# A change to a kernel

A Trainium2 kernel in Tile for eight cores. Each change is traced through the code before it is run; then its result is given, and at the end why.

## The inputs

From the reference program:

~~~python
D_MODEL = 1024
BATCH = 1
SEQ = 256
DEPTH = 2
CHUNK = 64
Q_BLOCK = 128
EPS = 1e-6
ROPE_BASE = 10000.0
RET_HEADS = 4
RET_DK = 128
RET_DV = 256
RET_QK = RET_HEADS * RET_DK
RET_V = RET_HEADS * RET_DV
LRU_WIDTH = D_MODEL
LRU_BLOCKS = 8
LRU_BW = LRU_WIDTH // LRU_BLOCKS
CONV_W = 4
LRU_C = 8.0
FOX_HEADS = 8
FOX_DH = 128
FOX_W = FOX_HEADS * FOX_DH
D_FF = 4 * D_MODEL
N_BRANCH = 3
SPLITS = (RET_QK, RET_QK, RET_V, RET_V, LRU_WIDTH, LRU_WIDTH, FOX_W, FOX_W, FOX_W, FOX_HEADS, N_BRANCH * D_MODEL)
D_IN = 2 * RET_QK + 2 * RET_V + 2 * LRU_WIDTH + 3 * FOX_W + FOX_HEADS + N_BRANCH * D_MODEL
kernel_name = 'chunk_causal_hybrid_retention_rglru_fox_block'
_drawn_inputs = setup_float32
def setup_float32(seed: int = 0) -> dict:
    key = jax.random.key(0)
    ks = jax.random.split(key, 28)
    f32 = jnp.float32
    L, D = DEPTH, D_MODEL
    def nrm(k, shape, scale):
        return jax.random.normal(k, shape, f32) * scale
    a0 = jax.random.uniform(ks[14], (L, LRU_WIDTH), f32, 0.9, 0.999)
    s = a0 ** (1.0 / LRU_C)
    lam = jnp.log(s) - jnp.log1p(-s)
    return {
        'x': nrm(ks[0], (BATCH, SEQ, D), 1.0),
        'c': nrm(ks[1], (BATCH, D), 1.0),
        'ada_w': nrm(ks[2], (L, D, 6 * D), D ** -0.5),
        'ada_b': nrm(ks[3], (L, 6 * D), 0.02),
        'norm_pre_mix': 1.0 + nrm(ks[4], (L, D), 0.05),
        'norm_post_mix': 1.0 + nrm(ks[5], (L, D), 0.05),
        'norm_pre_mlp': 1.0 + nrm(ks[6], (L, D), 0.05),
        'norm_post_mlp': 1.0 + nrm(ks[7], (L, D), 0.05),
        'w_in': nrm(ks[8], (L, D, D_IN), D ** -0.5),
        'conv_w': nrm(ks[9], (L, CONV_W, LRU_WIDTH), CONV_W ** -0.5),
        'conv_b': nrm(ks[10], (L, LRU_WIDTH), 0.02),
        'lru_w_a': nrm(ks[11], (L, LRU_BLOCKS, LRU_BW, LRU_BW), LRU_BW ** -0.5),
        'lru_b_a': nrm(ks[12], (L, LRU_WIDTH), 0.02),
        'lru_w_x': nrm(ks[13], (L, LRU_BLOCKS, LRU_BW, LRU_BW), LRU_BW ** -0.5),
        'lru_b_x': nrm(ks[15], (L, LRU_WIDTH), 0.02),
        'lru_lambda': lam,
        'fox_b_f': jax.random.uniform(ks[16], (L, FOX_HEADS), f32, 1.0, 5.0),
        'ret_w_o': nrm(ks[17], (L, RET_V, D), RET_V ** -0.5),
        'lru_w_o': nrm(ks[18], (L, LRU_WIDTH, D), LRU_WIDTH ** -0.5),
        'fox_w_o': nrm(ks[19], (L, FOX_W, D), FOX_W ** -0.5),
        'w_out': nrm(ks[20], (L, D, D), D ** -0.5),
        'mlp_w1': nrm(ks[21], (L, D, D_FF), D ** -0.5),
        'mlp_w2': nrm(ks[22], (L, D_FF, D), D_FF ** -0.5),
    }
def setup_float32(seed=0):
    import zlib
    import numpy as np
    out = dict(_drawn_inputs(seed))
    spreads = {}
    factors = {'conv_b': 3.109, 'lru_b_a': 34.473, 'lru_b_x': 8.0}
    for name, (base, spread) in spreads.items():
        noise = np.random.default_rng([zlib.crc32(name.encode()), seed]).standard_normal(out[name].shape)
        drawn = base * np.exp(spread * noise) if base else spread * noise
        out[name] = jnp.asarray(drawn.astype(out[name].dtype))
    for name, factor in factors.items():
        out[name] = (out[name] * factor).astype(out[name].dtype)
    return out
def setup_inputs():
    return {k: jnp.asarray(v).astype(jnp.bfloat16) for k, v in setup_float32(0).items()}
~~~

## The kernel

This version passes the check below.

~~~python
import numpy as np
from concourse import mybir
import concourse.bass as bass
BF = mybir.dt.bfloat16
F32 = mybir.dt.float32
AF = mybir.ActivationFunctionType
ALU = mybir.AluOpType
AX = mybir.AxisListType
S, D, L, NCORE = 256, 1024, 2, 8
EPS = 1e-6
CLAMP = 40.0
GC = 2.0 * 0.7978845608028654
def input_shard_spec():
    return {}
def _bf16(a):
    import ml_dtypes
    return np.ascontiguousarray(a.astype(ml_dtypes.bfloat16))
def _consts():
    p = np.arange(128)
    ident = np.eye(128)
    rot = np.zeros((128, 128))
    for d in range(64):
        rot[d, d + 64] = -1.0
        rot[d + 64, d] = 1.0
    inv = (10000.0 ** (-np.arange(64, dtype=np.float32) / 64)).astype(np.float32)
    ang = np.arange(S, dtype=np.float32)[None, :] * inv[:, None]
    cos = np.concatenate([np.cos(ang)] * 2, axis=0)
    sin = np.concatenate([np.sin(ang)] * 2, axis=0)
    same = (p[:, None] // 8 == p[None, :] // 8).astype(np.float64)
    cb = np.concatenate([ident, rot.T, cos, sin, same / D], axis=1)
    t = np.arange(S)
    dec = np.zeros((8, 128, 386))
    for c in range(8):
        lg = np.log(1.0 - 2.0 ** (-5.0 - c // 2))
        dt = np.abs(t[:, None] - t[None, :])
        ok = (t[:, None] // 64) <= (t[None, :] // 64)
        m = np.where(ok, np.exp(dt * lg), 0.0) * 128 ** -0.5
        dec[c, :, :256] = m[:128]
        dec[c, :, 256:384] = m[128:, 128:]
        dec[c, :, 384 + c % 2] = 1.0
    return _bf16(cb), _bf16(dec.reshape(1024, 386))
def kernel(tc, ins, outs):
    nc = tc.nc
    cbn, decn = _consts()
    cb_d = nc.inline_tensor(cbn, name="c_bf")
    dec_d = nc.inline_tensor(decn, name="c_dec")
    sync, act, dve, pool_e, pe = nc.sync, nc.scalar, nc.vector, nc.gpsimd, nc.tensor
    groups = [list(range(NCORE))]
    with tc.sbuf_pool(name="sb", bufs=1) as sb, tc.psum_pool(name="ps", bufs=1) as pp:
        def T(shape, dt, name, tag=None, bufs=1):
            return sb.tile(shape, dt, name=name, tag=tag or name, bufs=bufs)
        def tmp(name, dt=F32, n=256):
            return T([128, n], dt, name, tag=f"tmp{n}{'f' if dt == F32 else 'b'}", bufs=9 if n == 256 else 8)
        def col(name, n=1):
            return T([128, n], F32, name, tag=f"col{n}", bufs=16)
        def big():
            return pp.tile([128, 512], F32, name="big", tag="big", bufs=4)
        def sm():
            return pp.tile([128, 512], F32, name="sm", tag="sm", bufs=2)
        zt = T([128, 512], BF, "zt")
        dve.memset(zt[:], 0.0)
        last = [None]
        def mm(*a, **k):
            last[0] = pe.matmul(*a, **k)
            return last[0]
        def spin(n, after=True):
            d = pp.tile([128, 512], F32, name="spin", tag="spin", bufs=1)
            if after:
                with tc.issue_after(last[0].ins):
                    for _ in range(n):
                        pe.matmul(d[:], zt[:, 0:128], zt[:], start=True, stop=True)
            else:
                for _ in range(n):
                    pe.matmul(d[:], zt[:, 0:128], zt[:], start=True, stop=True)
        def smb():
            return pp.tile([128, 1024], BF, name="smb", tag="sm", bufs=2)
        cb = T([128, 896], BF, "cb")
        xn_in = [T([128, D], BF, f"xin{t}") for t in range(2)]
        for t in range(2):
            act.dma_start(out=xn_in[t][:], in_=ins["x"][0][t * 128:(t + 1) * 128, :])
        sync.dma_start(out=cb[:, 0:128], in_=cb_d[:, 0:128])
        rowA = T([96, 128], BF, "rowA")
        pool_e.dma_start(out=rowA[:], in_=ins["ada_b"].rearrange("l (r p) -> (l r) p", p=128))
        rowB = T([80, 128], BF, "rowB")
        for i, nm in enumerate(("norm_pre_mix", "norm_post_mix", "norm_pre_mlp", "norm_post_mlp")):
            pool_e.dma_start(out=rowB[16 * i:16 * i + 16, :], in_=ins[nm].rearrange("l (r p) -> (l r) p", p=128))
        act.preload_act_table_set("natural_log_exp_and_others")
        pid = nc.sync.partition_id()
        pida = nc.gpsimd.partition_id()
        cf = T([128, 256], F32, "cf")
        selj = T([128, 8, 128], BF, "selj")
        dec = T([128, 386], BF, "dec")
        tom = T([128, 384], BF, "tom")
        ident, rotT, cos, sin = cb[:, 0:128], cb[:, 128:256], cb[:, 256:512], cb[:, 512:768]
        tri, ones, mask = (tom[:, i * 128:(i + 1) * 128] for i in range(3))
        triones = tom[:, 0:256]
        grp, identf = cf[:, 0:128], cf[:, 128:256]
        idpar = T([128, 2, 128], BF, "idpar")
        modrx = [T([128, 8, n], F32, f"modrx{i}") for i, n in enumerate((16, 16, 16, 16, 32))]
        hT = {i: [T([128, 128, 8], BF, f"hT{i}{t}") for t in range(2)] for i in (1, 2, 3)}
        yT = [[T([128, 8, 256], BF, f"yT{l}{b}") for b in range(3)] for l in range(L)]
        rx = [[T([128, D], BF, f"rx{i}{t}") for t in range(2)] for i in range(4)]
        fin = [T([128, 8, 128], BF, f"fin{t}") for t in range(2)]
        flat = lambda ls: [a for b in ls for a in b]
        shared = [t[:] for t in modrx + flat(hT.values()) + flat(yT) + flat(rx) + fin]
        hist = []
        def load(out, in_):
            i = sync.dma_start(out=out, in_=in_)
            if len(hist) >= 4:
                tc.add_manual_dep(i.ins, hist[-4].ins.name,
                                  mybir.DependencyInfo(mybir.DependencyClass.Sync, mybir.DependencyReason.DATA),
                                  reason="load depth")
            hist.append(i)
        c128 = pid * 128
        W, ada = {}, {}
        smr = T([16, 128], BF, "smr")
        bf = T([128, L], BF, "bf")
        xb = [T([128, 128], BF, f"xb{t}") for t in range(2)]
        pend = {}
        def later(g, fn):
            pend.setdefault(g, []).append(fn)
        def release(g, after=None):
            n0 = len(hist)
            for fn in pend.pop(g, ()):
                fn()
            if after is not None and len(hist) > n0:
                tc.add_manual_dep(hist[n0].ins, after.ins.name,
                                  mybir.DependencyInfo(mybir.DependencyClass.Sync, mybir.DependencyReason.DATA),
                                  reason="load group")
        def load_ada(l, ch):
            a = T([128, 2048], BF, f"ada{l}{ch}", tag="ada", bufs=3)
            for q in range(2):
                load(a[:, q * 1024:(q + 1) * 1024],
                     ins["ada_w"][l][bass.ds(pid * 128, 128), ch * 2048 + q * 1024:ch * 2048 + (q + 1) * 1024])
            ada[l, ch] = a
        small = sync.dma_start
        cT = T([128, 1], BF, "cT")
        small(out=cT[:], in_=ins["c"].rearrange("b (p o) -> (b p) o", o=1)[bass.ds(pid * 128, 128), :])
        load_ada(0, 0)
        def load_cols(l, nm, src, off, n=128):
            w = T([128, 8, n], BF, f"w{nm}{l}", tag=f"w{nm}")
            v = src.rearrange("(k p) n -> p k n", p=128)
            for q in range(2):
                load(w[:, 4 * q:4 * q + 4, :], v[:, 4 * q:4 * q + 4, bass.ds(off, n)])
            W[l, nm] = w
        def load_smalls():
            ad = pool_e.dma_start
            ad(out=smr[0:8, :], in_=ins["conv_w"].rearrange("l w c -> (l w) c")[:, bass.ds(pida * 128, 128)])
            for i, nm in enumerate(["conv_b", "lru_b_a", "lru_b_x", "lru_lambda"]):
                ad(out=smr[8 + 2 * i:10 + 2 * i, :], in_=ins[nm][:, bass.ds(pida * 128, 128)])
            for q in range(L):
                ad(out=bf[:, q:q + 1], in_=ins["fox_b_f"][q][bass.ds(pida, 1)].partition_broadcast(128))
        def load_consts():
            load(cb[:, 128:896], cb_d[:, 128:896])
            load(dec[:], dec_d[:][bass.ds(pid * 128, 128), :])
        def load_xb():
            for t in range(2):
                small(out=xb[t][:], in_=ins["x"][0].rearrange("s (j f) -> (s j) f", j=8)[bass.ds(pid * 128 + t * 1024, 128), :])
        win_off = {"lx": 3072, "fq": 5120, "fk": 6144, "ly": 4096, "rg": 2048, "g0": 8200, "g1": 9224, "g2": 10248}
        wo_nm = {"o0": "ret_w_o", "o1": "lru_w_o", "o2": "fox_w_o"}
        def load_one(l, nm):
            win = ins["w_in"][l]
            wv = win.rearrange("(k p) n -> p k n", p=128)
            if nm in win_off:
                load_cols(l, nm, win, pid * 128 + win_off[nm])
            elif nm in ("rq", "rk"):
                load_cols(l, nm, win, (pid // 2) * 128 + (512 if nm == "rk" else 0))
            elif nm in wo_nm:
                load_cols(l, nm, ins[wo_nm[nm]][l], pid * 128)
            elif nm == "a":
                wa = T([128, 2, 128], BF, f"wa{l}", tag="wa")
                for i, n_ in enumerate(["lru_w_a", "lru_w_x"]):
                    load(wa[:, i, :], ins[n_][l].rearrange("b i o -> (b i) o")[bass.ds(pid * 128, 128), :])
                W[l, "a"] = wa
            elif nm == "vf":
                W[l, "v"] = wvt = T([128, 8, 386], BF, f"wv{l}", tag="wv")
                load(wvt[:, :, 384:385], wv[:, :, bass.ds(pid + 8192, 1)])
            elif nm == "v":
                wvt = W[l, "v"]
                for q in range(2):
                    load(wvt[:, 4 * q:4 * q + 4, 0:128], wv[:, 4 * q:4 * q + 4, bass.ds(pid * 128 + 7168, 128)])
                for q in range(2):
                    load(wvt[:, 4 * q:4 * q + 4, 128:384], wv[:, 4 * q:4 * q + 4, bass.ds((pid // 2) * 256 + 1024, 256)])
            elif nm == "out":
                wo = T([128, D], BF, f"wout{l}", tag="wout")
                load(wo[:], ins["w_out"][l][bass.ds(pid * 128, 128), :])
                W[l, "out"] = wo
            elif nm in ("1a", "1b"):
                if nm == "1a":
                    W[l, "1"] = T([128, 8, 512], BF, f"w1{l}", tag="w1")
                for q in ((0, 1) if nm == "1a" else (2, 3)):
                    load(W[l, "1"][:, 2 * q:2 * q + 2, :], ins["mlp_w1"][l].rearrange("(k p) n -> p k n", p=128)[:, 2 * q:2 * q + 2, bass.ds(pid * 512, 512)])
            elif nm == "2":
                w2 = T([128, 4, D], BF, f"w2{l}", tag="w2")
                for q in range(4):
                    load(w2[:, q, :], ins["mlp_w2"][l][bass.ds(pid * 512 + q * 128, 128), :])
                W[l, "2"] = w2
            else:
                load_ada(l, int(nm[-1]))
        def queue(g, l, nms):
            for nm in nms.split():
                later(g, lambda nm=nm: load_one(l, nm))
        queue("start", 0, "lx fq fk a vf v")
        later("start", load_consts)
        queue("start", 0, "rq rk rg ly g2 g0 ada1 g1 o2 o0 o1 out ada2")
        later("start", load_xb)
        queue("start", 0, "1a")
        queue("mix", 0, "1b 2")
        queue("up", 1, "ada0 lx fq fk")
        queue("down0", 1, "a vf")
        queue("down1", 1, "v rq")
        queue("h0", 1, "rk")
        queue("next", 1, "ly rg g2 g0 ada1 ada2 g1 o2 o0 o1 out")
        queue("mix1", 1, "1a 1b 2")
        release("start")
        epst = T([128, 1], F32, "epst")
        dve.memset(epst[:], EPS)
        c40 = T([128, 1], F32, "c40")
        dve.memset(c40[:], CLAMP)
        tiny = T([128, 1], F32, "tiny")
        dve.memset(tiny[:], 1e-18)
        def sigm(dst, z, n):
            act.activation(dst, z, AF.Exp, scale=-1.0)
            act.activation(dst, dst, AF.Ln, bias=1.0)
            act.activation(dst, dst, AF.Exp, scale=-1.0)
        E0 = mybir.EngineType
        order0 = tc.manual_schedule(engines={E0.PE, E0.Activation, E0.DVE})
        order0.__enter__()
        cz = col("cz")
        dve.tensor_scalar(cz[:], cT[:], -CLAMP, None, ALU.max)
        csg = col("csg")
        sigm(csg[:], cz[:], 1)
        cs = T([128, 1], BF, "cs")
        dve.tensor_tensor(cs[:], csg[:], cT[:], ALU.mult)
        adabT = T([128, L, 48], F32, "adabT")
        gT = T([128, 4, L, 8], F32, "gT")
        gidx = {1: 0, 2: 1, 4: 2, 5: 3}
        n_sems = 5 + 6 + 6 + 8 + 2
        with tc.collective(replica_groups=groups, shared_outs=shared, sems=n_sems) as cc:
            sem_i = [0]
            def xchg(dst, src, **kw):
                s = cc.sems[sem_i[0]]
                sem_i[0] += 1
                inc = cc.remote_dma_broadcast_einops(dst, src, remote_sem=s, **kw)
                cc.wait_inc(s, inc, acquire=[dst])
            def gather(dst, src):
                xchg(dst, src, repeat="R p f -> S p R f")
            mod, Mcol = {}, {}
            def mods_send(i, l, v0, nv):
                n = 8 * nv
                ps = sm()
                for m in range(n):
                    cc_ = (v0 * 8 + m) * 128
                    a = ada[l, cc_ // 2048]
                    mm(ps[:, m:m + 1], a[:, cc_ % 2048:cc_ % 2048 + 128], cs[:], start=True, stop=True)
                if i == 0:
                    spin(12)
                def fin_():
                    mp = T([128, n], F32, f"mp{i}")
                    dve.tensor_copy(mp[:], ps[:, :n])
                    gather(modrx[i][:], mp[:])
                return fin_
            def mods_recv(i, l, v0, nv):
                n = 8 * nv
                M = T([128, nv, 8], F32, f"M{i}")
                mt = T([128, n], F32, f"mt{i}")
                dve.tensor_reduce(mt[:], modrx[i][:].rearrange("p r f -> p f r"), axis=AX.X, op=ALU.add)
                dve.tensor_tensor(M[:].rearrange("p v j -> p (v j)"), mt[:], adabT[:, l, v0 * 8:v0 * 8 + n], ALU.add)
                for m in range(nv):
                    v = v0 + m
                    if v in (1, 4):
                        dve.scalar_tensor_tensor(M[:, m, :], M[:, m, :], 1.0, gT[:, gidx[v], l, :], ALU.add, ALU.mult)
                    elif v in (2, 5):
                        dve.tensor_tensor(M[:, m, :], M[:, m, :], gT[:, gidx[v], l, :], ALU.mult)
                    Mcol[l, v] = M[:, m, :]
            mexp = {}
            def mods_spread(l, vs):
                for v in vs:
                    e = mexp[l, v] = T([128, 16, 8], F32, "mexp", bufs=4)
                    dve.tensor_copy(e[:], Mcol[l, v].unsqueeze(1).to_broadcast([128, 16, 8]))
            def mods_expand(l, vs):
                p3 = sm()
                o = T([128, len(vs), 128], F32, f"mod{l}{vs[0]}")
                for i, v in enumerate(vs):
                    pe.transpose(p3[:, i * 128:(i + 1) * 128], mexp[l, v][:].rearrange("p i j -> p (i j)"), identf)
                    mod[l, v] = o[:, i, :]
                act.copy(o[:].rearrange("p v f -> p (v f)"), p3[:, 0:len(vs) * 128])
            spin(10, False)
            mods_out = mods_send(0, 0, 0, 2)
            ss = col("xss", 2)
            jk = T([128, D], BF, "xsq", tag="part", bufs=2)
            act.activation(jk[:], xn_in[0][:], AF.Square, accum_out=ss[:, 0:1])
            jk = T([128, D], BF, "xsq", tag="part", bufs=2)
            dve.scalar_tensor_tensor(jk[:], xn_in[1][:], 1.0, xn_in[1][:], ALU.mult, ALU.mult, accum_out=ss[:, 1:2])
            mods_out()
            xr = col("xr", 2)
            act.activation(xr[:], ss[:], AF.Ln, scale=1.0 / D, bias=epst[:])
            act.activation(xr[:], xr[:], AF.Exp, scale=-0.5)
            xnb = xn_in
            dve.tensor_scalar(xnb[0][:], xnb[0][:], xr[:, 0:1], None, ALU.mult)
            dve.tensor_scalar(xnb[1][:], xnb[1][:], xr[:, 1:2], None, ALU.mult)
            load_smalls()
            pool_e.memset(tom[:], 1.0)
            pool_e.memset(mask, 0.0)
            pool_e.affine_select(tri, tri, pattern=[[1, 128]], base=0, channel_multiplier=-1, compare_op=ALU.is_ge, fill=0.0)
            pool_e.affine_select(mask, mask, pattern=[[-1, 128]], base=0, channel_multiplier=1, compare_op=ALU.is_ge, fill=-1e30)
            pool_e.memset(selj[:], 0.0)
            for r in range(8):
                pool_e.affine_select(selj[:], selj[:], pattern=[[-1, 8], [1, 128]], base=128 * r, channel_multiplier=-8,
                                     compare_op=ALU.not_equal, fill=1.0)
            pAB = smb()
            pe.transpose(pAB[:, 0:96], rowA[:], ident[:96, :96])
            pe.transpose(pAB[:, 128:208], rowB[:], ident[:80, :80])
            dve.tensor_copy(adabT[:], pAB[:, 0:96].rearrange("p (l r) -> p l r", l=L))
            dve.tensor_copy(gT[:], pAB[:, 128:192].rearrange("p (g l r) -> p g l r", g=4, l=L))
            ptxs = []
            for t in range(2):
                for u in range(2):
                    ptx = big()[:, 0:256].bitcast(BF)
                    for j in range(4):
                        pe.transpose(ptx[:, j * 128:(j + 1) * 128], xnb[t][:, (4 * u + j) * 128:(4 * u + j + 1) * 128], ident)
                    ptxs.append(ptx)
            mods_recv(0, 0, 0, 2)
            h0 = []
            for t in range(2):
                hh = []
                for u in range(2):
                    h = T([128, 4, 128], BF, f"h0{t}{u}")
                    for j in range(4):
                        A, B = (Mcol[0, v][:, 4 * u + j:4 * u + j + 1] for v in (1, 0))
                        src = ptxs[2 * t + u][:, j * 128:(j + 1) * 128]
                        if u:
                            act.activation(h[:, j, :], src, AF.Identity, scale=A, bias=B)
                        else:
                            dve.tensor_scalar(h[:, j, :], src, A, B, ALU.mult, ALU.add)
                    hh.append(h)
                h0.append(hh)
            ptv = smb()
            pe.transpose(ptv[:, 0:16], smr[:], ident[:16, :16])
            vec = T([128, 16], F32, "vec")
            dve.tensor_copy(vec[:], ptv[:, 0:16])
            lam = vec[:, 14:16]
            lab = col("lab", 2)
            dve.scalar_tensor_tensor(lab[:], lam, -1.0, lam, ALU.mult, ALU.max)
            act.activation(lab[:], lab[:], AF.Exp, scale=-1.0)
            act.activation(lab[:], lab[:], AF.Ln, bias=1.0)
            lmn = col("lmn", 2)
            dve.tensor_scalar(lmn[:], lam, 0.0, None, ALU.min)
            sp = col("lsp", 2)
            dve.tensor_tensor(sp[:], lab[:], lmn[:], ALU.subtract)
            n8 = T([128, L], F32, "n8")
            dve.tensor_scalar(n8[:], sp[:], -8.0, None, ALU.mult)
            n16 = T([128, L], F32, "n16")
            dve.tensor_scalar(n16[:], sp[:], -16.0, None, ALU.mult)
            bff = T([128, L], F32, "bff")
            dve.tensor_copy(bff[:], bf[:])
            cdiag = T([128, 8, 128], BF, "cdiag")
            dve.tensor_copy(identf, ident)
            for i in range(8):
                dve.tensor_scalar(cdiag[:, i, :], ident, vec[:, i:i + 1], None, ALU.mult)
            order0.__exit__(None, None, None)
            x = [T([128, 128], F32, f"x0{t}") for t in range(2)]
            def load_x():
                for t in range(2):
                    dve.tensor_copy(x[t][:], xb[t][:])
            def rsqrt(src):
                lv = col("lv")
                act.activation(lv[:], src, AF.Ln, bias=epst[:])
                r = col("rr")
                act.activation(r[:], lv[:], AF.Exp, scale=-0.5)
                return r
            def sumsq(dst, src):
                jk = T([128, 128], BF, "sqj", bufs=2)
                act.activation(jk[:], src, AF.Square, accum_out=dst)
            def ms_init(xs):
                out = []
                for xt in xs:
                    ss = col("ss0")
                    sumsq(ss[:], xt[:])
                    p1 = sm()
                    pe.matmul(p1[:, 0:1], grp, ss[:], start=True, stop=True)
                    o = T([128, 1], F32, "ms0", bufs=2)
                    dve.tensor_scalar(o[:], p1[:, 0:1], EPS, None, ALU.add)
                    out.append(o)
                return out
            class Post:
                def __init__(self, rxs, G, xs, ms, nm, nxt=None):
                    self.rxs, self.G, self.xs, self.ms, self.nm, self.nxt = rxs, G, xs, ms, nm, nxt
                    self.p, self.m, self.st, self.p1, self.r1, self.r2, self.hb, self.a, self.sc = ([None, None] for _ in range(9))
                    self.xo, self.mso = [None, None], [None, None]
                def front(self, t, alloc):
                    p = self.p[t] = alloc()
                    for j in range(8):
                        pe.matmul(p[:, 0:128], selj[:, j, :], self.rxs[t][:, j * 128:(j + 1) * 128], start=j == 0, stop=j == 7)
                    s_ = self.st[t] = T([128, 3], F32, "st3", bufs=4)
                    m = self.m[t] = tmp("m", F32, 128)
                    dve.tensor_tensor(m[:], p[:, 0:128], self.G, ALU.mult)
                    sumsq(s_[:, 0:1], p[:, 0:128])
                    if self.nxt:
                        jk = tmp("xmj", BF, 128)
                        dve.scalar_tensor_tensor(jk[:], m[:], 2.0, self.xs[t][:], ALU.mult, ALU.mult, accum_out=s_[:, 1:2])
                        jk = tmp("mmj", BF, 128)
                        dve.scalar_tensor_tensor(jk[:], m[:], 1.0, m[:], ALU.mult, ALU.mult, accum_out=s_[:, 2:3])
                def mean(self, t):
                    n = 3 if self.nxt else 1
                    self.p1[t] = sm()
                    pe.matmul(self.p1[t][:, 0:n], grp, self.st[t][:, 0:n], start=True, stop=True)
                def c_r1(self, t, step=None):
                    if step != 1:
                        self.lv1 = col("lv")
                        act.activation(self.lv1[:], self.p1[t][:, 0:1], AF.Ln, bias=epst[:])
                        if step == 0:
                            return
                    self.r1[t] = col("rr")
                    act.activation(self.r1[t][:], self.lv1[:], AF.Exp, scale=-0.5)
                    if self.nxt:
                        sc = self.sc[t] = T([128, 1], F32, "sc2", bufs=4)
                        dve.tensor_copy(sc[:], self.p1[t][:, 1:2])
                    o = self.xo[t] = T([128, 128], F32 if self.nxt else BF, f"{self.nm}{t}")
                    dve.scalar_tensor_tensor(o[:], self.m[t][:], self.r1[t][:], self.xs[t][:], ALU.mult, ALU.add)
                    if not self.nxt:
                        gather(fin[t][:], o[:])
                def c_a(self, t):
                    a_ = self.a[t] = col("a_")
                    act.activation(a_[:], self.p1[t][:, 2:3], AF.Identity, scale=self.r1[t][:], bias=self.sc[t][:])
                def c_xa(self, t):
                    x_ = self.m[t] = tmp("xa", F32, 128)
                    dve.tensor_tensor(x_[:], self.xo[t][:], self.nxt[0], ALU.mult)
                def c_r2(self, t):
                    lv = col("lv2")
                    act.activation(lv[:], self.a[t][:], AF.Ln, scale=self.r1[t][:], bias=self.ms[t][:])
                    r = self.r2[t] = col("r2")
                    act.activation(r[:], lv[:], AF.Exp, scale=-0.5)
                def c_h(self, t):
                    h = self.hb[t] = tmp("hb", BF, 128)
                    dve.scalar_tensor_tensor(h[:], self.m[t][:], self.r2[t][:], self.nxt[1], ALU.mult, ALU.add)
                def c_ms(self, t):
                    b_ = self.mso[t] = T([128, 1], F32, f"ms{self.nm}{t}")
                    dve.tensor_scalar(b_[:], self.a[t][:], self.r1[t][:], self.ms[t][:], ALU.mult, ALU.add)
                def send(self, t):
                    p2 = smb()
                    pe.transpose(p2[:, 0:128], self.hb[t][:], ident)
                    hs = T([128, 128], BF, "hs", bufs=4)
                    done = act.copy(hs[:], p2[:, 0:128])
                    gather(self.nxt[2][t][:].rearrange("p (r i) j -> p r (i j)", r=8), hs[:])
                    return done
                def pair(self):
                    self.c_r1(0)
                    self.c_a(0)
                    self.c_r1(1, 0)
                    self.c_r2(0)
                    self.c_xa(0)
                    self.c_r1(1, 1)
                    self.c_h(0)
                    self.c_a(1)
                    self.c_xa(1)
                    self.c_r2(1)
                    self.send(0)
                    self.c_h(1)
                    done = self.send(1)
                    for t in range(2):
                        self.c_ms(t)
                    return done
            def a2a(part, dst):
                xchg(dst[:], part[:], rearrange="R (S i) f -> S (R i) f")
            def layer(l, x, ms, H, nat):
                w = lambda nm: W[l, nm]
                def tok(h, k):
                    return h[k // 4][:, k % 4, :] if nat else h[:, :, k]
                def proj(ps, nm, t, c0):
                    o = ps[:, c0 + t * 128:c0 + (t + 1) * 128]
                    for k in range(8):
                        pe.matmul(o, w(nm)[:, k, :], tok(H[t], k), start=k == 0, stop=k == 7)
                E = mybir.EngineType
                order = tc.manual_schedule(engines={E.PE, E.Activation, E.DVE})
                order.__enter__()
                both = lambda ps, nm, c0: [proj(ps, nm, t, c0) for t in range(2)]
                pL = pp.tile([128, 512], F32, name="pl", tag="pl", bufs=1)
                pA = big()
                for t in range(2):
                    proj(pL, "lx", t, 0)
                    proj(pA, "fq", t, 0)
                    proj(pA, "fk", t, 256)
                    if t == 0 and not nat:
                        spin(1, False)
                xp = T([128, 260], BF, "xp")
                dve.memset(xp[:, 0:3], 0.0)
                act.copy(xp[:, 3:259], pL[:, 0:256])
                kf = T([128, 256], BF, "kf")
                dve.tensor_copy(kf[:], pA[:, 256:512])
                qf = T([128, 256], BF, "qf")
                act.mul(qf[:], pA[:, 0:256], 128 ** -0.5)
                pU = sm()
                for i in range(4):
                    pe.matmul(pU[:, 0:256], cdiag[:, l * 4 + i, :], xp[:, i:i + 256], start=i == 0, stop=i == 3)
                ub = T([128, 256], BF, "ub")
                act.activation(ub[:], pU[:, 0:256], AF.Identity, bias=vec[:, 8 + l:9 + l])
                if l == 0:
                    par = col("par", 2)
                    dve.tensor_copy(par[:], dec[:, 384:386])
                    for a in range(2):
                        dve.tensor_scalar(idpar[:, a, :], ident, par[:, a:a + 1], None, ALU.mult)
                    dve.tensor_copy(grp, cb[:, 768:896])
                vf = T([128, 2, 128], BF, "vf")
                vr = T([128, 2, 256], BF, "vr")
                z = T([128, 2], F32, "z")
                zl = T([128, 512], F32, "zl", tag="z512")
                for t in range(2):
                    pv = big()
                    for k in range(8):
                        pe.matmul(pv[:, 0:385], tok(H[t], k), w("v")[:, k, 0:385], start=k == 0, stop=k == 7)
                    dve.tensor_scalar(z[:, t:t + 1], pv[:, 384:385], bff[:, l:l + 1], None, ALU.add)
                    if t == 0:
                        pZ = sm()
                        for i in range(2):
                            pe.matmul(pZ[:, 256 * i:256 * i + 256], w("a")[:, i, :], ub[:], start=True, stop=True)
                        act.copy(vf[:, t, :], pv[:, 0:128])
                        act.copy(vr[:, t, :], pv[:, 128:384])
                        for i in range(2):
                            dve.tensor_scalar(zl[:, 256 * i:256 * i + 256], pZ[:, 256 * i:256 * i + 256],
                                              vec[:, 10 + 2 * i + l:11 + 2 * i + l], -CLAMP, ALU.add, ALU.max)
                        el = T([128, 512], F32, "el")
                        act.activation(el[:], zl[:], AF.Exp, scale=-1.0)
                    pv1 = pv
                az = col("az", 2)
                dve.scalar_tensor_tensor(az[:], z[:], -1.0, z[:], ALU.mult, ALU.max)
                act.activation(az[:], az[:], AF.Exp, scale=-1.0)
                lz = col("lz", 2)
                act.activation(lz[:], az[:], AF.Ln, bias=1.0)
                mz = col("mz", 2)
                dve.tensor_scalar(mz[:], z[:], 0.0, None, ALU.min)
                act.activation(el[:], el[:], AF.Ln, bias=1.0)
                act.copy(vf[:, 1, :], pv1[:, 0:128])
                nlf = col("nlf", 2)
                dve.tensor_tensor(nlf[:], lz[:], mz[:], ALU.subtract)
                hi = T([128, 2], BF, "hi")
                nb = T([128, 2, 2, 128], BF, "nb")
                lo = col("lo", 2)
                dve.tensor_copy(hi[:], nlf[:])
                for t in range(2):
                    dve.tensor_scalar(nb[:, t, 0, :], ones, nlf[:, t:t + 1], None, ALU.mult)
                dve.tensor_tensor(lo[:], nlf[:], hi[:], ALU.subtract)
                for t in range(2):
                    dve.tensor_scalar(nb[:, t, 1, :], ones, lo[:, t:t + 1], None, ALU.mult)
                act.copy(vr[:, 1, :], pv1[:, 128:384])
                rr = tmp("r")
                act.activation(rr[:], el[:, 0:256], AF.Exp, scale=-1.0)
                pR = big()
                for t in range(2):
                    proj(pR, "rq", t, 0)
                    proj(pR, "rk", t, 256)
                P = T([128, 384], BF, "P")
                rs = col("rs", 2)
                ri = col("ri", 2)
                nm = col("nm", 2)
                sc_ = []
                for t in range(2):
                    n = 128 * (t + 1)
                    s_ = sm()
                    sc_.append(s_)
                    pe.matmul(s_[:, :n], qf[:, t * 128:(t + 1) * 128], kf[:, :n], start=True, stop=False)
                    pe.matmul(s_[:, n - 128:n], ident, mask, start=False, stop=False)
                    for e in range(2):
                        pe.matmul(s_[:, :n], nb[:, 0, e, :], triones[:, :n], start=False, stop=not t and e == 1)
                    if t:
                        for e in range(2):
                            pe.matmul(s_[:, 128:256], nb[:, 1, e, :], tri, start=False, stop=e == 1)
                qk = T([128, 512], BF, "qk")
                act.copy(qk[:], pR[:])
                pRo = big()
                pe.matmul(pRo[:], rotT, qk[:], start=True, stop=True)
                b2 = lambda a: a.unsqueeze(1).to_broadcast([128, 2, 256])
                r3 = lambda a: a.rearrange("p (a n) -> p a n", a=2)
                t1 = T([128, 2, 256], BF, "rt1")
                pool_e.tensor_tensor(t1[:], r3(qk[:]), b2(cos), ALU.mult)
                for t in range(2):
                    n = 128 * (t + 1)
                    dve.tensor_reduce(nm[:, t:t + 1], sc_[t][:, :n], axis=AX.X, op=ALU.max, negate=True)
                for t in range(2):
                    n, o0 = 128 * (t + 1), 128 * t
                    act.activation(P[:, o0:o0 + n], sc_[t][:, :n], AF.Exp, bias=nm[:, t:t + 1], accum_out=rs[:, t:t + 1])
                t2 = T([128, 2, 256], BF, "rt2")
                dve.tensor_tensor(t2[:], r3(pRo[:]), b2(sin), ALU.mult)
                for t in range(2):
                    n, o0 = 128 * (t + 1), 128 * t
                    dve.reciprocal(ri[:, t:t + 1], rs[:, t:t + 1])
                    dve.tensor_scalar(P[:, o0:o0 + n], P[:, o0:o0 + n], ri[:, t:t + 1], None, ALU.mult)
                qkr = T([128, 2, 256], BF, "qkr")
                dve.tensor_tensor(qkr[:], t1[:], t2[:], ALU.add)
                a2 = tmp("a2")
                act.activation(a2[:], rr[:], AF.Exp, scale=n16[:, l:l + 1])
                w1m = tmp("w1m")
                pool_e.tensor_scalar(w1m[:], a2[:], -1.0, 1.0, ALU.mult, ALU.add)
                av = tmp("av")
                act.activation(av[:], rr[:], AF.Exp, scale=n8[:, l:l + 1])
                ly = pL[:, 256:512]
                pG = big()
                pT = smb()
                both(pG, "rg", 0)
                for i in range(3):
                    pe.transpose(pT[:, i * 128:(i + 1) * 128], P[:, i * 128:(i + 1) * 128], ident)
                PT = T([128, 384], BF, "PT")
                act.copy(PT[:], pT[:, 0:384])
                lw = tmp("lw")
                act.activation(lw[:], w1m[:], AF.Ln, bias=tiny[:])
                pS0 = sm()
                pe.matmul(pS0[:, 0:256], qkr[:, 1, 0:128], qkr[:, 0, :], start=True, stop=True)
                pe.matmul(pS0[:, 256:384], qkr[:, 1, 128:256], qkr[:, 0, 128:256], start=True, stop=True)
                proj(pL, "ly", 0, 256)
                sT = T([128, 384], BF, "sT")
                dve.tensor_tensor(sT[:], pS0[:, 0:384], dec[:, 0:384], ALU.mult)
                pO = sm()
                pe.matmul(pO[:, 0:256], vf[:, 0, :], PT[:, 0:256], start=True, stop=False)
                pe.matmul(pO[:, 128:256], vf[:, 1, :], PT[:, 256:384], start=False, stop=True)
                yfox = T([128, 256], BF, "yfox")
                act.copy(yfox[:], pO[:, 0:256])
                gather(yT[l][2][:], yfox[:])
                cm = tmp("cm")
                dve.scalar_tensor_tensor(cm[:], lw[:], 0.5, el[:, 256:512], ALU.mult, ALU.subtract)
                sgr = tmp("sgr")
                act.activation(sgr[:], pG[:, 0:256], AF.Relu, bias=c40[:])
                gx = tmp("gx")
                act.activation(gx[:], cm[:], AF.Exp)
                uu = tmp("uu")
                pool_e.tensor_tensor(uu[:], gx[:], ub[:], ALU.mult)
                act.activation(sgr[:], sgr[:], AF.Exp, scale=-1.0, bias=c40[:])
                pRO = [big(), big()]
                mv = T([128, 2, 2], F32, "bmv", bufs=2)
                for t in range(2):
                    o = pRO[t][:, 0:256]
                    pe.matmul(o, sT[:, t * 128:(t + 1) * 128], vr[:, 0, :], start=True, stop=t == 0)
                    if t:
                        pe.matmul(o, sT[:, 256:384], vr[:, 1, :], start=False, stop=True)
                    st = T([128, 6], F32, "bst", bufs=2)
                    dve.bn_stats(st[:], o)
                    dve.bn_aggr(mv[:, t, :], st[:])
                proj(pL, "ly", 1, 256)
                both(pG, "g2", 256)
                pg = big()
                both(pg, "g0", 0)
                mods_out = mods_send(4, 1, 2, 4) if l else mods_send(1, 0, 2, 2)
                rlv = col("rlv", 2)
                act.activation(rlv[:], mv[:, :, 1], AF.Ln, bias=epst[:])
                act.activation(rlv[:], rlv[:], AF.Exp, scale=-0.5)
                y2 = tmp("y2")
                act.activation(y2[:], ly, AF.Square, scale=0.044715 ** 0.5)
                act.activation(sgr[:], sgr[:], AF.Ln, bias=1.0)
                g2 = T([128, 256], F32, "tg2")[:]
                act.activation(g2, pG[:, 256:512], AF.Relu, bias=c40[:])
                act.activation(sgr[:], sgr[:], AF.Exp, scale=-1.0)
                act.activation(g2, g2, AF.Exp, scale=-1.0, bias=c40[:])
                yn = T([128, 2, 256], BF, "yn")
                for t in range(2):
                    dve.tensor_scalar(yn[:, t, :], pRO[t][:, 0:256], mv[:, t, 0:1], rlv[:, t:t + 1],
                                      ALU.subtract, ALU.mult)
                yc = tmp("yc")
                dve.scalar_tensor_tensor(yc[:], y2[:], 1.0, ly, ALU.add, ALU.mult)
                zc = tmp("zc")
                dve.tensor_scalar(zc[:], yc[:], GC, -CLAMP, ALU.mult, ALU.max)
                sgl = tmp("sgl")
                act.activation(sgl[:], zc[:], AF.Exp, scale=-1.0)
                act.activation(g2, g2, AF.Ln, bias=1.0)
                act.activation(sgl[:], sgl[:], AF.Ln, bias=1.0)
                act.activation(g2, g2, AF.Exp, scale=-1.0)
                act.activation(sgl[:], sgl[:], AF.Exp, scale=-1.0)
                mods_out()
                pRT = sm()
                for t in range(2):
                    for a in range(2):
                        pe.matmul(pRT[:, t * 128:(t + 1) * 128], yn[:, t, a * 128:(a + 1) * 128], idpar[:, a, :],
                                  start=a == 0, stop=a == 1)
                srg = tmp("srg")
                dve.tensor_tensor(srg[:], sgr[:], pG[:, 0:256], ALU.mult)
                yret = T([128, 256], BF, "yret")
                dve.tensor_tensor(yret[:], pRT[:, 0:256], srg[:], ALU.mult)
                gather(yT[l][0][:], yret[:])
                both(pg, "g1", 256)
                hs = tmp("hscan")
                dve.tensor_tensor_scan(hs[:], av[:], uu[:], 0.0, ALU.mult, ALU.add)
                yh = tmp("yh")
                dve.tensor_tensor(yh[:], hs[:], ly, ALU.mult)
                ylru = T([128, 256], BF, "ylru")
                dve.tensor_tensor(ylru[:], sgl[:], yh[:], ALU.mult)
                gather(yT[l][1][:], ylru[:])
                t01 = T([128, 512], F32, "tg01")
                tg = {0: t01[:, 0:256], 1: t01[:, 256:512], 2: g2}
                dve.tensor_scalar(t01[:], pg[:], -CLAMP, None, ALU.max)
                sigm(t01[:], t01[:], 512)
                first = (2, 3, 4, 5) if l else (2, 3)
                mods_recv(4 if l else 1, l, 2, len(first))
                mods_spread(l, first)
                def partial(t, lhs_fn, rhs_fn, ks, nk, pt_, po):
                    for c, (lo_, hi_) in enumerate(((0, 512), (512, 768), (768, 1024))):
                        for k in ks:
                            pe.matmul(po[c][:, 0:hi_ - lo_], lhs_fn(k, t), rhs_fn(k, lo_, hi_), start=k == 0, stop=k == nk - 1)
                        if ks[-1] == nk - 1:
                            if c == 1:
                                dve.tensor_copy(pt_[:, lo_:hi_], po[c][:, 0:hi_ - lo_])
                            else:
                                done = act.copy(pt_[:, lo_:hi_], po[c][:, 0:hi_ - lo_])
                    return done if ks[-1] == nk - 1 else None
                def pbuf(nm, t):
                    return T([128, D], BF, f"{nm}{t}", tag="part", bufs=2)
                mg = [T([128, 128], BF, f"mg{t}") for t in range(2)]
                acc = [None, None]
                wo_ = lambda k, c0, c1: w("out")[:, c0:c1]
                for b in (2, 0, 1):
                    for t in range(2):
                        po = sm() if b == 1 else big()
                        ts = slice(t * 128, (t + 1) * 128)
                        for r in range(8):
                            pe.matmul(po[:, 0:128], w(f"o{b}")[:, r, :], yT[l][b][:, r, ts], start=r == 0, stop=r == 7)
                        m = tmp(f"mb", F32, 128)
                        dve.tensor_tensor(m[:], tg[b][:, ts], po[:, 0:128], ALU.mult)
                        if acc[t] is None:
                            acc[t] = m
                        else:
                            na = mg[t] if b == 1 else tmp("acc", F32, 128)
                            dve.tensor_tensor(na[:], acc[t][:], m[:], ALU.add)
                            acc[t] = na
                    if b != 1:
                        spin(4 if b == 2 else 1, False)
                for t in range(2):
                    pt_ = pbuf("pmix", t)
                    done = partial(t, lambda k, t: mg[t][:], wo_, (0,), 1, pt_, [big(), big(), big()] if t == 0 else [big(), sm(), sm()])
                    a2a(pt_, rx[2 * l][t])
                release("mix1" if l else "mix", done)
                if l == 0:
                    mods_send(2, 0, 4, 2)()
                mods_expand(l, first)
                if l == 0:
                    load_x()
                    ms = ms_init(x)
                spin(3, False)
                h2 = hT[2 * l + 1]
                pm = Post(rx[2 * l], mod[l, 2], x, ms, f"x2{l}", True)
                pm.front(0, big)
                pm.front(1, big)
                if l == 0:
                    mods_recv(2, 0, 4, 2)
                    mods_spread(0, (4, 5))
                    mods_expand(0, (4, 5))
                for t in range(2):
                    pm.mean(t)
                spin(6, False)
                pm.nxt = (mod[l, 4], mod[l, 3], h2)
                done = pm.pair()
                if l == 0:
                    release("up", done)
                spin(3, False)
                x2, ms2 = pm.xo, pm.mso
                f1 = [[T([128, 2, 128], BF, f"f1{t}{u}") for u in range(2)] for t in range(2)]
                pf = [[big(), big()], [big(), big()]]
                def up(t, u):
                    for q in range(2):
                        for k in range(8):
                            c0 = (2 * u + q) * 128
                            pe.matmul(pf[t][u][:, q * 128:(q + 1) * 128], w("1")[:, k, c0:c0 + 128], h2[t][:, :, k],
                                      start=k == 0, stop=k == 7)
                    r_ = T([128, 256], BF, "relu", bufs=2)
                    act.activation(r_[:], pf[t][u][:, 0:256], AF.Relu)
                    dve.tensor_tensor(f1[t][u][:].rearrange("p a n -> p (a n)"), r_[:], r_[:], ALU.mult)
                fl = lambda k, t: f1[t][k // 2][:, k % 2, :]
                w2_ = lambda k, c0, c1: w("2")[:, k, c0:c1]
                up(0, 0)
                up(0, 1)
                up(1, 0)
                if l == 0:
                    mods_send(3, 1, 0, 2)()
                pt_ = pbuf("pffn", 0)
                done = partial(0, fl, w2_, range(4), 4, pt_, [sm(), sm(), pL])
                a2a(pt_, rx[2 * l + 1][0])
                if l == 0:
                    release("down0", done)
                up(1, 1)
                pt_ = pbuf("pffn", 1)
                po = [big(), big(), big()]
                partial(1, fl, w2_, (0, 1), 4, pt_, po)
                if l == 0:
                    mods_recv(3, 1, 0, 2)
                    mods_spread(1, (1, 0))
                done = partial(1, fl, w2_, (2, 3), 4, pt_, po)
                a2a(pt_, rx[2 * l + 1][1])
                if l == 0:
                    release("down1", done)
                    mods_expand(1, (1, 0))
                pm = Post(rx[2 * l + 1], mod[l, 5], x2, ms2, f"x3{l}", l == 0)
                pm.front(0, big)
                pm.mean(0)
                pm.c_r1(0)
                if l == 0:
                    spin(4, False)
                    pm.nxt = (mod[1, 1], mod[1, 0], hT[2])
                    pm.c_a(0)
                    pm.c_xa(0)
                    pm.front(1, big)
                    pm.c_r2(0)
                    pm.c_h(0)
                    release("h0", pm.send(0))
                    pm.mean(1)
                    pm.c_ms(0)
                    spin(3, False)
                    pm.c_r1(1)
                    pm.c_a(1)
                    pm.c_xa(1)
                    pm.c_r2(1)
                    pm.c_h(1)
                    release("next", pm.send(1))
                    pm.c_ms(1)
                else:
                    pm.front(1, big)
                    pm.mean(1)
                    pm.c_r1(1)
                order.__exit__(None, None, None)
                return pm.xo, pm.mso
            x, ms = layer(0, x, None, h0, True)
            layer(1, x, ms, hT[2], False)
        o = outs[0].rearrange("b (t r i) (j f) -> t (i j) r (b f)", t=2, r=8, j=8)
        for t in range(2):
            (sync, act)[t].dma_start(out=o[t], in_=fin[t][:])
~~~

## The check

Each version is built for the chip and then run in the instruction-level simulator with its race detector on. The run must end, and the outputs must be finite and agree with the reference within bounds. A version can fail by a data race, a semaphore race, a deadlock, NaN or inf, wrong values, a read of memory that it has not written, or a refusal by the build. The simulator fills memory that was never written with NaN and refuses most reads of bytes that still belong to an earlier tile. Tile gives a tile its slot at its first write; tiles of one tag take their slots in the order in which the code first writes them, while other ready work may be reordered; a deadlock over slots is found when the kernel is built.

## Change 1, to the kernel above

~~~diff
--- before.py
+++ after.py
@@ -204,8 +204,7 @@
         later("start", load_consts)
         queue("start", 0, "rq rk rg ly g2 g0 ada1 g1 o2 o0 o1 out ada2")
         later("start", load_xb)
-        queue("start", 0, "1a")
-        queue("mix", 0, "1b 2")
+        queue("mix", 0, "1a 1b 2")
         queue("up", 1, "ada0 lx fq fk")
         queue("down0", 1, "a vf")
         queue("down1", 1, "v rq")
@@ -278,8 +277,8 @@
                 for v in vs:
                     e = mexp[l, v] = T([128, 16, 8], F32, "mexp", bufs=4)
                     dve.tensor_copy(e[:], Mcol[l, v].unsqueeze(1).to_broadcast([128, 16, 8]))
-            def mods_expand(l, vs):
-                p3 = sm()
+            def mods_expand(l, vs, p3=None):
+                p3 = p3 or sm()
                 o = T([128, len(vs), 128], F32, f"mod{l}{vs[0]}")
                 for i, v in enumerate(vs):
                     pe.transpose(p3[:, i * 128:(i + 1) * 128], mexp[l, v][:].rearrange("p i j -> p (i j)"), identf)
@@ -405,6 +404,9 @@
                     n = 3 if self.nxt else 1
                     self.p1[t] = sm()
                     pe.matmul(self.p1[t][:, 0:n], grp, self.st[t][:, 0:n], start=True, stop=True)
+                    if self.nxt:
+                        sc = self.sc[t] = T([128, 1], F32, "sc2", bufs=4)
+                        dve.tensor_copy(sc[:], self.p1[t][:, 1:2])
                 def c_r1(self, t, step=None):
                     if step != 1:
                         self.lv1 = col("lv")
@@ -413,9 +415,6 @@
                             return
                     self.r1[t] = col("rr")
                     act.activation(self.r1[t][:], self.lv1[:], AF.Exp, scale=-0.5)
-                    if self.nxt:
-                        sc = self.sc[t] = T([128, 1], F32, "sc2", bufs=4)
-                        dve.tensor_copy(sc[:], self.p1[t][:, 1:2])
                     o = self.xo[t] = T([128, 128], F32 if self.nxt else BF, f"{self.nm}{t}")
                     dve.scalar_tensor_tensor(o[:], self.m[t][:], self.r1[t][:], self.xs[t][:], ALU.mult, ALU.add)
                     if not self.nxt:
@@ -444,11 +443,12 @@
                     done = act.copy(hs[:], p2[:, 0:128])
                     gather(self.nxt[2][t][:].rearrange("p (r i) j -> p r (i j)", r=8), hs[:])
                     return done
-                def pair(self):
+                def pair(self, rest):
                     self.c_r1(0)
                     self.c_a(0)
                     self.c_r1(1, 0)
                     self.c_r2(0)
+                    rest()
                     self.c_xa(0)
                     self.c_r1(1, 1)
                     self.c_h(0)
@@ -730,21 +730,24 @@
                 mods_expand(l, first)
                 if l == 0:
                     load_x()
-                    ms = ms_init(x)
                 spin(3, False)
                 h2 = hT[2 * l + 1]
                 pm = Post(rx[2 * l], mod[l, 2], x, ms, f"x2{l}", True)
                 pm.front(0, big)
                 pm.front(1, big)
                 if l == 0:
+                    pm.ms = ms_init(x)
+                for t in range(2):
+                    pm.mean(t)
+                if l == 0:
                     mods_recv(2, 0, 4, 2)
                     mods_spread(0, (4, 5))
-                    mods_expand(0, (4, 5))
-                for t in range(2):
-                    pm.mean(t)
                 spin(6, False)
-                pm.nxt = (mod[l, 4], mod[l, 3], h2)
-                done = pm.pair()
+                def rest():
+                    if l == 0:
+                        mods_expand(0, (4, 5), pL)
+                    pm.nxt = (mod[l, 4], mod[l, 3], h2)
+                done = pm.pair(rest)
                 if l == 0:
                     release("up", done)
                 spin(3, False)
~~~

### Trace

1. The diff in order.
   - H1: "1a" of layer 0 moves from group "start" to the head of group "mix" (tile `w10`, tag `w1`, sync loads).
   - H2: `mods_expand` takes an optional PSUM tile `p3`.
   - H3 and H4: the copy of `p1[t][:, 1:2]` into `sc` (tag `sc2`, bufs 4) moves from `c_r1` to `mean`.
   - H5: `pair` takes `rest` and calls it after `c_r2(0)`.
   - H6: in layer 0 `ms_init(x)` moves behind both fronts and is stored as `pm.ms`. Both `mean` calls move before `mods_recv(2, 0, 4, 2)`. The expansion of (4,5) and the setting of `pm.nxt` move into `rest`, with `pL` as the PSUM tile.

2. H1: does every weight still exist before its use? `release("mix", done)` runs the closures in queue order, so "1a" creates `W[0,"1"]` and loads q=0,1. Then "1b" loads q=2,3 into that same object, and "2" creates `W[0,"2"]`. The first reader is `up(0, 0)`, traced after the release, and it reads k=0..7, all of which the four quarter loads cover. Layer 1's "1a" takes tag `w1` (bufs 1) at "mix1", after every layer 0 read in program order.

3. H1: can the loads wait in a circle? `hist[n0]` is now the first load of "1a". It waits on `hist[-4]`, an earlier load of "start", and on `done`, the last `act.copy` of the mix partials. That copy needs `mg`, `wout` and PSUM, none of which comes from "1a". `load_xb` does not depend on it, being still in "start". The group "up" comes after "2" on sync and waits on `send(1)`, and nothing before `send(1)` reads w1 or w2. No cycle forms.

4. H2: which tile does `p3 = p3 or sm()` pick? Calls without the argument pass None, so they take `sm()` as before. With `pL` the name holds a PSUM tile of [128,512] F32, an object in which nothing printed defines a false value. The transposes write columns 0:128 and 128:256, F32 in and F32 out, with `identf` written in the opening schedule. `act.copy` then reads 0:256 into `o`, 256 columns wide. The shapes agree.

5. H6: what does `pL` hold at that moment? Columns 0:256 held lx, read by the copy into `xp`. Columns 256:512 held ly, read by `y2`, `yc` and `yh`. All of these precede `gather(yT[l][1]...)`, far before `rest`. The next user is `partial(0, ..., [sm(), sm(), pL])`, whose chunk 768:1024 writes `pL[:, 0:256]` with `start=k == 0`. The PSUM page of the Trainium skill says a start matmul clears the bank's written bits and overwrites, so the transposes' remains are harmless. No accumulation group is open in that bank during the transposes. The copy from `pL` is an access to the same tile before that write, so it is ordered by the tracked write-after-read. The bank count stays 4+2+1+1 = 8.

6. H3/H4: is `sc` written before `c_a` under every branch? In the mix Post, `nxt` is True when `mean` runs, so both `sc[0]` and `sc[1]` are set. In layer 0's down Post, `nxt` is True at `mean(0)` and a tuple at `mean(1)`; both are true. In layer 1's down Post `nxt` is False and n=1; no column 1 is read and `c_a` is never called. Where `nxt` holds, `mean` multiplies n=3 columns, so column 1 is written before the copy. `front` fills `st[:, 0:3]` first. Tag `sc2` sees 2+2+2 tiles over 4 slots; layer 1's pair takes the slots of the mix pair of layer 0, read long before.

7. The bank of `p1[t]` is now read by the vector copy and then by the scalar `Ln` in `c_r1`. The skill's PSUM page says two engines reading one bank and quadrant at once collide. Both are accesses to one tile, and same-bank pairs of two engines within a tensor are serialised, so an order exists.

8. Slots of tag `sm` (bufs 2) in layer 0, in order of first write: mods_send(2), expand(2,3), ms_init x0, ms_init x1, p1[0], p1[1], then the two `smb` of `send`. p1[0] takes the slot of ms_init x0, whose last reader is the `tensor_scalar` into `o`; this precedes `mean` on the vector queue. The old code wanted an `sm` for expand(4,5) before the means; in `rest` it would have had to displace p1[0], but `pL` avoids that. `send(0)` takes p1[0]'s slot, last read by `c_a(0)`. `send(1)` takes p1[1]'s, last read by `c_a(1)`, ahead of both sends. No slot cycle.

9. H6: does a None reach an instruction? Post receives `ms=None` in layer 0, and `pm.ms` is assigned before `pair`. Only `c_r2` and `c_ms` read `self.ms`, both in `pair`. The local `ms` is not read again, since `x2, ms2 = pm.xo, pm.mso`. `ms_init` needs `x`, filled by `load_x` before the fronts, and `grp`, written early in layer 0.

10. H5: is the early part of `pair` free of the missing `mod[0,4]`? `c_r1(0)` tests only the truth of `nxt`, still True, and gives an F32 `xo`. `c_a(0)`, `c_r1(1, 0)` and `c_r2(0)` index no `nxt`. `rest()` then fills `mod[0,4]` and reads `mod[0,3]`. The latter exists from `first=(2,3)`. `c_xa(0)` is the first to use `nxt[0]`. `lv1` is set for t=1 before `rest` and read in `c_r1(1, 1)`; `rest` leaves it alone.

11. Fixed orders: could PE, scalar and vector block one another? Vector: ms_init, both `sc`, mods_recv, spread, `xo[0]`, xa. PE: fronts, ms_init, means, spin, transposes, sends. Scalar: front squares, ms_init squares, pair's Ln/Exp for t=0, the `pL` copy, then `Exp` for t=1. The transposes need the spread; the spread needs modrx[2], sent before the fronts with no need of anything here. `xo[0]` follows spread and needs `r1[0]`, which depends only on mean(0). The `pL` copy needs the transposes, and `c_xa(0)` needs that copy. Every edge points forward in the trace.

12. Other rotations: tag `col1` gains no tiles. From `ss0` through the two `r2` are 12 tiles over 16 slots, so none of them has to wait for the slot that `r1` holds until `c_ms`. `mexp` (bufs 4) holds 2,3,4,5; (1,1) and (1,0) reuse the first two after their transposes. The exchange calls keep their order and count, so each semaphore index is unchanged.

13. Weighing: no step leaves a fault. The riskiest new access is the transposes into `pL`. It closes because ly's last reader `yh` comes earlier and the `pL` partial starts with `start=k == 0` after the copy. The values are computed by the same formulas, so the forecast is that the version passes.

Verdict before the run: it passes the check (chance of passing: 92 in 100).

### Result

The version passed the check.

## Why change 1 passed

A near version deadlocked:

~~~text
concourse.bass_interp.DeadlockException: Deadlock detected!
Tile pl_1052 (needed by I-1054, InstMatmult from kernel.py::284) is waiting for a slot of tag 'pl' (without tag= or offset=, a tile's tag is its name) of pool 'ps' (bufs=1); all of that tag's slots are held by pl_418.
If the tiles on a line above must be live at the same time, raise bufs= for their tag or give some of them another tag.
Core 0, ins I-1055, InstMatmult from kernel.py::284 deadlocked waiting for instruction I-1054, InstMatmult from kernel.py::284 to start in instruction I-1055
[cut]
~~~

From that version to this one:

~~~diff
--- before.py
+++ after.py
@@ -746,5 +746,5 @@
                 def rest():
                     if l == 0:
-                        mods_expand(0, (4, 5), pp.tile([128, 512], F32, name="pl", tag="pl", bufs=1))
+                        mods_expand(0, (4, 5), pL)
                     pm.nxt = (mod[l, 4], mod[l, 3], h2)
                 done = pm.pair(rest)
~~~

The riskiest place is the PSUM tile of the moved expansion. `rest` runs `mods_expand(0, (4, 5), pL)`, so the transposes write the `pl` tile that layer 0 already holds. Its earlier contents are finished with: lx went into `xp`, and ly was last read by `yh`. The next user, `partial(0, fl, w2_, range(4), 4, pt_, [sm(), sm(), pL])`, starts over with `start=k == 0`, after the `act.copy` in `mods_expand`.

The near version wrote `pp.tile([128, 512], F32, name="pl", tag="pl", bufs=1)` there instead. The message names the rule: tile `pl_1052`, needed by I-1054, waits for a slot of tag `pl` with one buffer, held by `pl_418`.

By the code, `pl_418` is layer 0's `pL`: the new tile is made only under `l == 0`, and `pL` of that layer is the only tile of the tag written before it. It can be released only after its last accesses, which are in that `partial`. Those accesses come later in the order that `tc.manual_schedule` fixes on the PE. The PE thus stops at the transpose, ahead of the matmuls of that `partial`, and the copy that would free the slot needs them. I-1055, from the same source line, waits behind I-1054.

Passing the existing tile asks for no second slot, so only the ordinary write-after-read order remains. The deadlock gave no program, so nothing reached a chip.

The trace in hindsight. The forecast was right. Step 5 decided it: it names the later `partial` that still writes `pL[:, 0:256]` and shows that reusing the same tile is harmless. Step 11 adds that every edge points forward. Recounted: banks 4+2+1+1 = 8; 12 tiles of tag `col1`; `sc2` takes 2+2+2 over 4 slots; the `sm` order in step 8 holds.

Step 4 rested on the truth value of a tile in `p3 or sm()`, whose definition is not printed; the pass settles that the kernel builds and gives right values with it. What happens with a new `pl` tile was not considered in the trace; the near run shows it.

To carry over. When work is moved onto a one-buffer PSUM tag under a fixed engine order, check whether the current holder still has accesses later in that order: a new tile of the tag then waits on work behind itself, while reusing the holder needs only that its old contents are dead and its next group starts afresh.
